# A change to a kernel

A Trainium2 kernel in raw Bass. Each change is traced through the code before it is run; then its result is given, and at the end why.

## The inputs

From the reference program:

~~~python
D_MODEL = 1024
BATCH = 1
SEQ = 1024
DEPTH = 1
DEC_BATCH = 8
DEC_SEQ = 1
PAST_LEN = 1024
PAGE_SIZE = 128
M_HEADS = 4
M_DQK = 64
M_DV = 128
M_CHUNK = 64
GATE_CAP = 15.0
N_HEADS = 8
N_KV = 2
HEAD_DIM = 64
HPG = N_HEADS // N_KV
CMP_BLOCK = 32
SEL_BLOCK = 64
TOP_K = 16
WINDOW = 512
Q_BLOCK = 128
ROPE_DIM = HEAD_DIM // 4
ROPE_THETA = 500000.0
D_FF = ((8 * D_MODEL // 3 + 255) // 256) * 256
EPS = 1e-6
NEG = -1e30
MQK = M_HEADS * M_DQK
MV = M_HEADS * M_DV
NQ = N_HEADS * HEAD_DIM
NKV = N_KV * HEAD_DIM
SPLITS = (('mq', MQK), ('mk', MQK), ('mv', MV), ('mo', MV), ('mi', M_HEADS), ('mf', M_HEADS),
          ('nq', NQ), ('nkv', 6 * NKV), ('ng', 3 * N_HEADS), ('ga', D_MODEL), ('gb', D_MODEL))
D_IN = sum(n for _, n in SPLITS)
kernel_name = 'hybrid_mlstm_nsa_decode_step'
~~~

The reference program's inputs, by name, type and shape:

~~~text
x_prompt: float32 [1, 1024, 1024]
x_sample: float32 [8, 1, 1024]
c_prompt: float32 [1, 1024]
c_sample: float32 [8, 1024]
cache_cmp_kv: float32 [1, 80, 128, 2, 2, 64]
cache_slc_kv: float32 [1, 80, 128, 2, 2, 64]
cache_win_kv: float32 [1, 8, 512, 2, 2, 64]
state_mlstm_C: float32 [1, 8, 4, 64, 128]
state_mlstm_n: float32 [1, 8, 4, 64]
state_mlstm_m: float32 [1, 8, 4]
page_table: int32 [8, 8]
g_pre_mix: float32 [1, 1024]
g_post_mix: float32 [1, 1024]
g_pre_ffn: float32 [1, 1024]
g_post_ffn: float32 [1, 1024]
w_ada: float32 [1, 1024, 6144]
b_ada: float32 [1, 6144]
w_in: float32 [1, 1024, 4896]
b_in: float32 [1, 4896]
mlstm_norm_w: float32 [1, 512]
w_cmp_k: float32 [1, 32, 64]
w_cmp_v: float32 [1, 32, 64]
w_proj_a: float32 [1, 512, 1024]
w_proj_b: float32 [1, 512, 1024]
w_out: float32 [1, 1024, 1024]
w_up: float32 [1, 1024, 5632]
w_down: float32 [1, 2816, 1024]
~~~

## The kernel

This version passes the check below. Parts that the changes do not touch are left out, as marked.

~~~python
from contextlib import ExitStack
import itertools
import numpy as np
import concourse.bass as bass
from concourse import mybir
ALU = mybir.AluOpType
ACT = mybir.ActivationFunctionType
AX = mybir.AxisListType
F32 = mybir.dt.float32
FR = mybir.dt.float32r
I32 = mybir.dt.int32
P = 128
D = 1024
KD = D // P
SEQ = 1024
NT = SEQ // P
NS = 8
TOK = SEQ + NS
TG = TOK // 3
MH, DQK, DV = 4, 64, 128
NH, NKV, HD = 8, 2, 64
HPG = NH // NKV
CAP = 15.0
CMP, SEL, WIN = 32, 64, 512
PAST, PAGE = 1024, 128
NPAGE = PAST // PAGE
NCMP = SEQ // CMP
DFF = 2816
KF = DFF // P
# ... lines 30 to 32 left out
C_NQ, C_KV, C_NG, C_GA, C_GB, D_IN = 1544, 2056, 2824, 2848, 3872, 4896
MIX = C_GA
PA = C_NQ // 4
# ... lines 36 to 42 stand in the diff
    parts = {}
    parts["ident"] = np.eye(P)
    parts["causal_st"] = np.where(p[:, None] <= p[None, :], 0.0, NEG)
# ... lines 46 to 52 left out
    half = HD // 8
# ... lines 54 to 59 left out
    parts["ssin"] = np.broadcast_to(np.sin(sang), (P, half))
    r = np.arange(P)
    parts["own_new"] = np.where((r[:, None] // NH) == np.arange(NS)[None, :], 0.0, NEG)
# ... lines 63 to 68 stand in the diff
    for k, v in parts.items():
        at[k] = (n, n + v.shape[1])
        n += v.shape[1]
    return np.concatenate([v.astype(np.float32) for v in parts.values()], axis=1), at
CONST, CAT = constants()
class Tally:
    def __init__(self, sem):
        self.sem, self.base, self.n, self.trip, self.per = sem, 0, 0, None, 0
# ... lines 77 to 79 left out
    def end(self, trips):
        assert self.n == self.per, f"{self.sem.name}: per trip {self.n}, not {self.per}"
# ... lines 82 to 86 left out
def build(nc, t, outs):
    (y_prompt, y_sample, cmp_prompt, slc_prompt, win_prompt, C_prompt, n_prompt, m_prompt,
     cmp_sample, slc_sample, win_sample, C_sample, n_sample, m_sample) = outs
    with ExitStack() as ctx:
        def sb(name, shape, dt=F32):
            return ctx.enter_context(nc.sbuf_tensor(name, shape, dt))
        def sem(name):
            return ctx.enter_context(nc.semaphore(name))
        ps = ctx.enter_context(nc.psum_tensor("ps", [P, 8, 512], F32))
        const = sb("const", [P, CONST.shape[1]])
        def cst(name, rows=P):
            return const[0:rows, CAT[name][0]:CAT[name][1]]
        ident = cst("ident")
# ... lines 100 to 107 left out
        ones = sb("ones", [P, P])
# ... lines 109 to 113 left out
        xn, hT, arena = (place[n] for n in ("xn_", "hT_", "arena_"))
        def fr(name, within, at, *shape):
            return nc.alloc_sbuf_tensor_at(name, [P, *shape], FR, offset=place[within] + 4 * at)
        def room(at, *shape, rows=P):
            n = int(np.prod(shape))
            assert at + n <= ARENA, (at, shape)
            v = arena[0:rows, at:at + n]
            if len(shape) == 2:
                v = v.rearrange("p (a b) -> p a b", a=shape[0])
            if len(shape) == 3:
                v = v.rearrange("p (a b c) -> p a b c", a=shape[0], b=shape[1])
            return v
# ... lines 126 to 137 left out
            return modrow[(2 if c >= NC1 else 0) + c % 2]
        def ada_banks(c):
# ... lines 140 to 145 stand in the diff
        at = NT * MIX + MIX
        yaT = room(at, MH, TOK)
        at += MH * TOK
# ... lines 149 to 192 left out
        def span_of(k):
            i = k // 2
            lo = max(0, i - WIN // P) if k % 2 == 0 else 0
# ... lines 196 to 236 left out
        SR = NS * NH
# ... lines 238 to 253 left out
        hv = take(32, DV)
        assert at <= 37984, at
        at = 37984
        sgm = [take(P, TG) for _ in range(2)]
        hmo, hw = take(32, DV), take(32, DV)
# ... lines 259 to 264 stand in the diff
        scr = {n: nc.dram_tensor(f"scratch_{n}", [NS, w], F32, kind="Internal").ap()
               for n, w in (("q", 256), ("k", 256), ("v", 512), ("o", 512), ("i", MH), ("f", MH), ("g", 3 * NH))}
# ... lines 267 to 279 left out
        KN = (KD, KF)
        slots = [[("arena", x) for x in (20544, 35936, 33888)], [("hT", s * 2048) for s in range(4)]]
        rw_raw = [[room(x, D) for _, x in slots[0]], [hT[:, :, :].rearrange("p a b -> p (a b)")[:, x:x + D] for _, x in slots[1]]]
        rw_lo = [[fr(f"rw_lo{r}{j}", w, x, D) for j, (w, x) in enumerate(slots[r])] for r in range(2)]
        rw_hi = [[fr(f"rw_hi{r}{j}", w, x + D, D) for j, (w, x) in enumerate(slots[r])] for r in range(2)]
        RW = (3, 4)
        ra_hi = [[fr(f"ra_hi{r}{j}", "arena", (22592, 22704)[r] + j * 768, 384) for j in range(3)] for r in range(2)]
        ra_lo = [[fr(f"ra_lo{r}{j}", "arena", (22592, 22704)[r] + j * 768 + 384, 384) for j in range(3)] for r in range(2)]
# ... lines 288 to 304 left out
        s_cT, s_vT, s_cS = sem("cT_ps"), sem("vT_ps"), sem("cT_silu")
        s_modps, s_mod, s_ss, s_ms, s_sd = (
            sem(n) for n in ("mod_ps", "mod", "ss", "meansq", "std"))
        s_xn, s_xT, s_xT_act, s_xT_dve = (sem(n) for n in ("xn", "xT", "xT_act", "xT_dve"))
        s_sT, s_sh = sem("sampleT"), sem("sample_h")
        s_wmix = [sem(f"wmix{s}") for s in range(2)]
        s_mixps, s_mix = sem("mix_ps"), sem("mix")
        s_rope, s_rows = sem("rope"), sem("rows_out")
        s_gate, s_tanh, s_gabs, s_gln, s_gRps, s_gR, s_rowps, s_rowsb, s_colps, s_bR = (
            sem(n) for n in ("gate", "tanh", "gabs", "gln", "gR_ps", "gR", "row_ps", "row_sb", "col_ps", "bR"))
        s_gexp, s_tokps, s_tok = sem("gexp"), sem("tok_ps"), sem("tok")
        s_ones, s_stage, s_qkps, s_qTs, s_kTs, s_zps, s_arg, s_we, s_Sps, s_w, s_st, s_h, s_C = (
            sem(n) for n in ("ones", "stage", "qk_ps", "qT", "kT", "z_ps", "w_arg", "w_exp", "S_ps", "w", "state_ps", "h", "C"))
        s_kvps, s_kvT, s_wc, s_cw, s_cps, s_cT2, s_gts = (
            sem(n) for n in ("kv_ps", "kvT", "w_cmp", "cmp_weighted", "cmp_ps", "cmpT", "gates"))
        s_S, s_max, s_exp, s_rec, s_scaled, s_cscaled, s_pv, s_comb = (
            sem(n) for n in ("att_S", "att_max", "att_exp", "att_sum_inv", "att_scaled", "att_cmp_scaled", "att_pv", "att_O_taken"))
        s_pt, s_ev = [sem("pt_A"), sem("pt_B")], [sem("ev_A"), sem("ev_B")]
        s_yb = sem("ybT_sample")
        s_scr, s_scrg, s_smp, s_newwin = sem("scratch"), sem("scratch_gates"), sem("sample_in"), sem("new_win")
# ... lines 325 to 334 stand in the diff
            return s_mgps, 4 * (max(u for u, unit in enumerate(mg_units) if unit[2] == load) + 1)
# ... lines 336 to 338 left out
        def values_landed(b):
# ... lines 340 to 347 stand in the diff
        s_upps, s_upact, s_updve, s_upused = sem("up_ps"), sem("up_act"), sem("up_dve"), sem("up_used")
        s_mo, s_y, s_yT, s_ya, s_ya2, s_hsd = sem("mo_sig"), sem("y"), sem("yT_ps"), sem("yaT"), sem("yaT_act"), sem("h_std")
        s_dve, s_act, s_pool = sem("dve_steps"), sem("act_steps"), sem("pool_steps")
        KVB, YTB = (0, 1, 3, 5), (6, 7, 2, 4)
        def freed(eng, rnd, step):
            g, k = divmod(step, KN[rnd])
            if k < KN[rnd] - 1:
                eng.wait_ge(s_rused, (0, 3 * (KN[0] - 1))[rnd] + g * (KN[rnd] - 1) + k + 1)
            else:
                eng.wait_ge(s_yps, 9 * rnd + 3 * (g + 1))
# ... lines 358 to 390 left out
        s_hsplit, s_whi, s_wlo = sem("h_split"), sem("w_hi"), sem("w_lo")
        @block.sync
        def _(sp):
# ... lines 394 to 406 left out
            def load_ada(c):
                dst, landed, _ = ada_chunk(c)
                if c >= 3:
                    sp.wait_ge(s_ada_used, {3: 1, 4: 2}.get(c, c))
# ... lines 411 to 417 stand in the diff
                    sp.dma_start(wmixB[j % 2][:, :, 0:B_HI[j - 4] - B_LO[j - 4]], w_in[:, :, B_LO[j - 4]:B_HI[j - 4]])\
# ... lines 419 to 421 left out
            sp.dma_start(bmix, t["b_in"][:, 0:MIX].partition_broadcast(P)).then_inc(s_vrow, 16)
# ... lines 423 to 515 left out
            def load_merge(load):
                w, (landed, _) = mg_weights(load), mg_landed(load)
                cols = slice((load % KD) * P, (load % KD + 1) * P)
# ... lines 519 to 564 left out
            def load_x(rnd, n):
                if n < NT:
                    x, dst = (t["x_prompt"][0], x1_dram)[rnd][n * P:(n + 1) * P, :], xr[rnd][n % 3]
                else:
                    x, dst = (t["x_sample"][:, 0, :], x1s_dram)[rnd], xr[rnd][n % 3][0:NS, :]
                sp.dma_start(dst, x).then_inc(s_xr[n % 3], 16)
            def store(rnd, n):
                if rnd == 0:
                    sp.wait_ge(s_out, n + 1)
                    dst, src = (x1_dram[n * P:(n + 1) * P, :], yt[0][n % 4]) if n < NT else (x1s_dram, yt[0][n % 4][0:NS, :])
                    sp.dma_start(dst, src).then_inc(s_stored[n % 3], 16)
                else:
                    sp.wait_ge(s_out, 9 + n + 1)
                    dst, src = ((y_prompt[0, n * P:(n + 1) * P, :], xr[1][n % 3]) if n < NT
# ... lines 579 to 637 left out
        @block.gpsimd
        def _(pool):
# ... lines 640 to 646 stand in the diff
            pool.wait_ge(s_ones, 2)
            pool.wait_ge(s_tok, 1)
# ... lines 649 to 689 left out
            def split_a(rnd, step):
                nonlocal pools
                g, k = divmod(step, KN[rnd])
                src = (merT, aT)[rnd]
                n = 384 if g < 2 else 264
                cols = slice(g * 384, g * 384 + n)
# ... lines 696 to 702 left out
                if step >= 3:
                    freed(pool, rnd, step - 3)
# ... lines 705 to 714 stand in the diff
                if n < NT:
                    pool.wait_ge(s_hTa, n + 1)
# ... lines 717 to 720 left out
                nc.gpsimd.tensor_copy(h_hi[:, :, cols], raw).then_inc(s_pool, 1)
                pool.wait_ge(s_pool, pools)
                nc.gpsimd.tensor_tensor(h_lo[:, :, cols], raw, h_hi[:, :, cols], ALU.subtract).then_inc(s_hsplit, 1)
# ... lines 724 to 738 left out
        def _(act):
# ... lines 740 to 788 left out
            nc.scalar.activation(gts, Pm[:, :, C_NG:C_NG + 24], ACT.Sigmoid).then_inc(s_gts, 1)
            for j in range(4):
                act.wait_ge(s_kvps, j + 1)
                if j == 0:
# ... lines 793 to 799 stand in the diff
                  .then_inc(s_ya2, 1)
            def att_exp(t):
# ... lines 802 to 804 left out
                if k is None:
# ... lines 806 to 808 left out
                    nc.scalar.activation(pc.rearrange("p i e c -> p e i c"),
                                         sp_[:, 256:768].rearrange("p (e i c) -> p e i c", e=2, c=NCMP), ACT.Exp).then_inc(s_exp, 1)
# ... lines 811 to 835 left out
            def samples_act(n):
# ... lines 837 to 861 left out
                if n == 22:
                    act.wait_ge(s_softm, 3)
                    nc.scalar.activation(Ssl, Ssl, ACT.Exp, bias=small[:, 1:2], accum_out=small[:, 5:6]).then_inc(s_softe, 1)
                if n == 24:
                    act.wait_ge(s_sPT, 1)
                    nc.scalar.activation(PTs[:, 0, :], ps[:, 4, :], ACT.Copy).then_inc(s_sPTe, 1)
            def rows_hi(rnd, step):
                act.wait_ge(*rw_count(rnd, step))
                nc.scalar.activation(rw_hi[rnd][step % RW[rnd]][:, :], rw_raw[rnd][step % RW[rnd]], ACT.Copy).then_inc(s_rhi, 1)
            samples_act(0)
            for u, (m, q, load) in enumerate(mg_units):
# ... lines 873 to 880 left out
                if 18 <= u < 21:
# ... lines 882 to 888 stand in the diff
                            act.wait_ge(s_stored[j], 16 * (n // 3))
                        act.wait_ge(s_xn2, n - 3)
                    else:
                        act.wait_ge(s_out, 9 + n - 3)
                nc.scalar.activation(yt[rnd][n % 4][0:r, :], ps[0:r, b:b + 2, :].rearrange("p b c -> p (b c)"), ACT.Square,
                                     accum_out=ss[0:r, n:n + 1]).then_inc(s_ytsq, 1)
# ... lines 895 to 897 left out
            def x1_sq(n):
                r = P if n < NT else NS
                act.wait_ge(s_out, n + 1)
                if n:
                    act.wait_ge(s_ss2, n)
                nc.scalar.activation(junk[0:r, :], yt[0][n % 4][0:r, :], ACT.Square, accum_out=ss[0:r, n:n + 1]).then_inc(s_ss2, 1)
# ... lines 904 to 974 left out
        def _(dve):
            own = Tally(s_dve)
            def step(ins):
                ins.then_inc(s_dve, 1)
                own.n += 1
                dve.wait_ge(s_dve, own.value())
# ... lines 981 to 1027 left out
            sT = ps[:, 4, 0:64].rearrange("p (k c) -> p k c", c=NS)
            step(nc.vector.tensor_tensor(hT[:, :, SEQ:TOK], sT, sc1[:, :, 1:9], ALU.mult))
# ... lines 1030 to 1060 stand in the diff
                    if lead:
                        v = pm[:, :, lo:lo + heads * HD].rearrange("p t (h d) -> p t h d", d=HD)
# ... lines 1063 to 1141 left out
            def m_back(c):
# ... lines 1143 to 1145 left out
                for h in range(MH):
                    src = ps[0:DQK, 7, h * (DV + 1):(h + 1) * (DV + 1)] if h < 3 else ps[0:DQK, 6, 2 * (DV + 1):3 * (DV + 1)]
# ... lines 1148 to 1162 left out
            for c in range(NT - 1):
                m_front(c + 1, (c + 1) % 2)
                mix_take()
                m_back(c)
                mix_take()
# ... lines 1168 to 1173 stand in the diff
            for c in range(NT):
                step(nc.vector.tensor_tensor(wexp, H4[:, c], H4[:, c], ALU.mult))
                step(nc.vector.tensor_reduce(hn[:, c * MH:(c + 1) * MH], wexp, AX.X, ALU.add))
                if c % 2:
                    mix_take()
            nc.vector.tensor_scalar(hn, hn, 1.0 / DV, EPS, ALU.mult, ALU.add).then_inc(s_h, 1)
            rope(P, Pm, [NT], KV_HEADS)
            dve.sem_inc(s_rope, 1)
            dve.wait_ge(s_hsd, 1)
            step(nc.vector.reciprocal(hn, hn))
            dve.wait_ge(s_mo, 1)
            for c in range(NT):
# ... lines 1186 to 1188 left out
                nc.vector.tensor_tensor(Pm[:, c, 512:1024], Pm[:, c, 512:1024], Pm[:, c, C_MO:C_MO + 512], ALU.mult).then_inc(s_y, 1)
                if c % 2:
                    mix_take()
                if c in (3, 5):
                    dve.wait_ge(s_kvps, c - 2)
                    dve.wait_ge(s_scrg, 32)
                    key_rows(nc.vector.tensor_copy, c - 3, (0,)).then_inc(s_kvT, 1)
            rope(P, Pm, [NT], ((C_NQ, NH),))
            dve.sem_inc(s_rope, 1)
            dve.wait_ge(s_cps, 1)
            for half in range(2):
                for g in range(NKV):
                    nc.vector.tensor_copy(kcdup[half * HD:(half + 1) * HD, g, :], ps[g * HD:(g + 1) * HD, 7, 0:NCMP])
# ... lines 1202 to 1209 left out
            def att_max(t):
# ... lines 1211 to 1221 left out
                kind, i, lo, nb = span_of(k)
# ... lines 1223 to 1261 left out
            def samples_dve(n):
                if n == 0:
                    dve.wait_ge(s_smp, 16 * 33)
                    for x in (sg, hg):
# ... lines 1266 to 1268 left out
                        step(nc.vector.tensor_tensor(x[:, 5:6], x[:, 6:7], x[:, 3:4], ALU.subtract))
                        step(nc.vector.memset(x[:, 6:8], 0.0))
                    nc.vector.tensor_copy(hg[:, 7:8], hg[:, 3:4]).then_inc(s_cg, 1)
# ... lines 1272 to 1278 stand in the diff
                                                HD ** -0.5, None, ALU.mult)
                    step(nc.vector.tensor_copy(knT, ps[:, 5, 64:80].rearrange("p (a b) -> p a b", a=2)))
                    dve.sem_inc(s_Qall, 1)
                if n == 2:
# ... lines 1283 to 1287 left out
                    nc.vector.tensor_reduce(sW[:, DV:DV + 2], hsum, AX.X, ALU.add).then_inc(s_sWd, 1)
                if n == 3:
                    dve.wait_ge(s_sWp, 1)
# ... lines 1291 to 1304 left out
                if n == 4:
# ... lines 1306 to 1312 left out
                    dve.sem_inc(s_sCn, 1)
                if n == 6:
# ... lines 1315 to 1324 left out
                    nc.vector.tensor_scalar(hg[:, 9:10], hg[:, 9:10], 1.0 / DV, EPS, ALU.mult, ALU.add).then_inc(s_sh2, 1)
                if n == 8:
                    dve.wait_ge(s_shd, 2)
                    step(nc.vector.reciprocal(hg[:, 9:10], hg[:, 9:10]))
                    step(nc.vector.tensor_scalar(hv, hv, hg[:, 9:10], None, ALU.mult))
# ... lines 1330 to 1336 stand in the diff
                    nc.vector.tensor_copy(Scm, ps[0:SR, 3, 64:64 + NCMP])
                    step(nc.vector.tensor_copy(Swn[:, 0:WIN], ps[0:SR, 2, :]))
                    nc.vector.tensor_tensor(Swn[:, WIN:], ps[0:SR, 3, 8:16], cst("own_new", SR), ALU.add)
                    nc.vector.tensor_tensor(Ssl[:, PAST:], ps[0:SR, 3, 0:8], cst("own_new", SR), ALU.add)
                    step(nc.vector.memset(Swn[:, 0:1], NEG))
                    nc.vector.tensor_reduce(small[:, 0:1], Scm, AX.X, ALU.max, negate=True).then_inc(s_softm, 1)
                    nc.vector.tensor_reduce(small[:, 2:3], Swn, AX.X, ALU.max, negate=True).then_inc(s_softm, 1)
                    step(nc.vector.memset(zrow, 0.0))
                if n == 20:
                    dve.wait_ge(s_softe, 1)
# ... lines 1347 to 1353 stand in the diff
                                                        ALU.is_equal, ALU.mult))
# ... lines 1355 to 1361 left out
                    nc.vector.tensor_reduce(small[:, 1:2], Ssl, AX.X, ALU.max, negate=True).then_inc(s_softm, 1)
                if n == 23:
                    dve.wait_ge(s_softe, 3)
# ... lines 1365 to 1369 left out
                    dve.sem_inc(s_soft, 1)
                if n == 24:
                    dve.wait_ge(s_sPT, 1)
                    nc.vector.tensor_copy(PTw[:, 0:256], ps[:, 5, 0:256])
# ... lines 1374 to 1380 stand in the diff
                                                    ps[g * HD:(g + 1) * HD, 0, h:SR:NH])
                    ins.then_inc(s_yb, 1)
            def rows_lo(rnd, step):
                dve.wait_ge(s_rhi, (0, 3 * KD)[rnd] + step + 1)
                nc.vector.tensor_tensor(rw_lo[rnd][step % RW[rnd]][:, :], rw_raw[rnd][step % RW[rnd]],
                                        rw_hi[rnd][step % RW[rnd]][:, :], ALU.subtract).then_inc(s_rlo, 1)
            samples_dve(0)
            for u, (m, q, load) in enumerate(mg_units):
# ... lines 1389 to 1394 left out
                nc.vector.tensor_tensor(merT[:, m, q * TG:(q + 1) * TG], sgm[0], sgm[1], ALU.add).then_inc(s_mgdve, 1)
# ... lines 1396 to 1402 left out
            def G_copy(rnd, samples):
                dve.wait_ge(s_Gps, 2 * rnd + 1 + samples)
                if samples:
                    src, dst = ps[0:NS, 6:8, :], Gsm[rnd]
                else:
                    src, dst = ps[:, 6:8, :], Gp[rnd]
                step(nc.vector.tensor_copy(dst, src.rearrange("p b c -> p (b c)")))
                dve.sem_inc(s_Gsb, 1)
            def take_y(rnd, n):
                r, G = (P, Gp[rnd]) if n < NT else (NS, Gsm[rnd])
                b = 2 * (n % 3)
# ... lines 1414 to 1419 stand in the diff
                dve.wait_ge(s_sd, count)
                step(nc.vector.reciprocal(rstd[:, 3 * g:3 * g + 3], rstd[:, 3 * g:3 * g + 3]))
            def add_x(rnd, n):
                r = P if n < NT else NS
                dve.wait_ge(s_xr[n % 3], 16 * (3 * rnd + n // 3 + 1))
                dve.wait_ge(s_ytdve, 9 * rnd + n + 1)
                x, y = xr[rnd][n % 3][0:r, :], yt[rnd][n % 4][0:r, :]
                nc.vector.scalar_tensor_tensor(x if rnd else y, y, rstd[0:r, n:n + 1], x, ALU.mult, ALU.add)\
                  .then_inc(s_out, 1)
# ... lines 1429 to 1478 left out
            def w_lo(place, count):
# ... lines 1480 to 1485 stand in the diff
            mean_sq(2)
# ... lines 1487 to 1496 left out
            nc.vector.tensor_tensor(h_lo[:, :, 7 * P:8 * P], hraw[1], h_hi[:, :, 7 * P:8 * P], ALU.subtract).then_inc(s_hsplit, 1)
            dve.wait_ge(s_sT, 2)
            step(nc.vector.tensor_tensor(hraw_s, ps[:, 6, 0:64].rearrange("p (k c) -> p k c", c=NS), sc2[:, :, 1:9], ALU.mult))
            nc.vector.tensor_tensor(hraw_s, hraw_s, modT[:, 24:32, 1:9], ALU.add).then_inc(s_sh, 1)
# ... lines 1501 to 1517 left out
            for g in range(3):
                for k in range(KF):
# ... lines 1520 to 1534 left out
                        inverse(8 + g - 1, g - 1)
# ... lines 1536 to 1541 stand in the diff
            inverse(10, 2)
            for n in groups3[2]:
                add_x(1, n)
        @block.tensor
        def _(pe):
# ... lines 1547 to 1551 left out
            nc.tensor.transpose(ps[:, 6, 0:96], vrows, ident[0:96, 0:96]).then_inc(s_vT, 1)
# ... lines 1553 to 1587 left out
            for k in range(KD):
                ins = nc.tensor.transpose(ps[:, 4, k * NS:(k + 1) * NS], xn[0:NS, 0, k * P:(k + 1) * P], ident[0:NS, 0:NS])
            ins.then_inc(s_sT, 1)
# ... lines 1591 to 1623 stand in the diff
            nc.tensor.transpose(ps[0:32, 5, 0:P], gi[:, 0:32], ident)
            nc.tensor.transpose(ps[0:32, 5, P:2 * P], lf[:, 0:32], ident).then_inc(s_gRps, 1)
# ... lines 1626 to 1628 left out
            nc.tensor.transpose(ps[0:1, 5, 32:64], bR[:, P - 1:P], ident[0:32, 0:32]).then_inc(s_rowps, 1)
# ... lines 1630 to 1632 left out
            nc.tensor.transpose(ps[0:32, 6, 1:2], row[:, 4, :], ident[0:1, 0:1]).then_inc(s_colps, 1)
# ... lines 1634 to 1637 left out
            nc.tensor.matmul(ps[:, 5, P:P + 32], ones[0:1, :], row[:, 5, :], start=True, stop=True).then_inc(s_tokps, 1)
# ... lines 1639 to 1684 left out
            for c in range(NT - 1):
# ... lines 1686 to 1688 left out
                m_back(c, c % 2)
                mix_unit()
# ... lines 1691 to 1696 stand in the diff
                for b in range(4):
                    ins = nc.tensor.transpose(ps[:, KVB[j], b * P:(b + 1) * P], Pm[:, (j % 2) * 4 + b, lo:lo + P], ident)
# ... lines 1699 to 1714 left out
            for tile in range(NT):
                ins = nc.tensor.matmul(ps[0:NCMP, 7, 64:64 + NKV * HD], cst("block")[:, 28 - 4 * tile:60 - 4 * tile],
# ... lines 1717 to 1723 stand in the diff
                    pe.wait_ge(s_cT2, 2)
                if c >= 4:
# ... lines 1726 to 1735 left out
            def att_q(j):
                lo = C_NQ + 2 * j * HD
# ... lines 1738 to 1743 left out
            def att_S(t):
                j, k, e = items[t]
                g, bank = j // 2, 2 * (t % 2)
# ... lines 1747 to 1756 left out
                kind, i, lo, nb = span_of(k)
                w = nb * P // 2
                for x in range(2):
                    rows, first = slice(x * HD, (x + 1) * HD), lo * P + x * w
                    cols = slice(512 - w, 512) if x == 0 else slice(0, w)
# ... lines 1762 to 1779 left out
            def att_PV(t):
                j, k, _ = items[t]
                kind, i, lo, nb = span_of(k)
# ... lines 1783 to 1812 left out
            def samples_pe(n):
                if n == 1:
                    for h in range(NH):
                        nc.tensor.transpose(ps[0:HD, 5, h * NS:(h + 1) * NS], Ps[:, C_NQ + h * HD:C_NQ + (h + 1) * HD], ident[0:NS, 0:NS])
# ... lines 1817 to 1823 stand in the diff
                        nc.tensor.matmul(ps[0:SR, 3, j * NS:(j + 1) * NS], Qall.rearrange("p b h -> p (b h)"), knT[:, j, :],
                                         start=True, stop=True)
                    pe.wait_ge(s_sWd, 1)
                    nc.tensor.matmul(ps[0:32, 3, 288:288 + DV + 2], cst("quarter"), sW, start=True, stop=True).then_inc(s_sWp, 1)
                if 5 <= n <= 19 and n % 2:
                    scores(n // 2 - 2)
                if 3 <= n <= 18 and n % 2:
                    b = (n - 3) // 2
                    pe.wait_ge(*keys_landed(b))
                    if n == 11:
                        pe.wait_ge(s_sya, 1)
# ... lines 1835 to 1837 left out
                if 3 <= n <= 18 and n % 2 == 0:
                    b, s = (n - 4) // 2, (n - 4) // 2 % 2
                    pe.wait_ge(s_pga, 2 * b + 1)
                    for j in range(WIN // P):
                        nc.tensor.transpose(ps[:, 4, j * P:(j + 1) * P], pg_win[s][:, j, :], ident)
                    pe.wait_ge(s_cmul, b + 1)
# ... lines 1844 to 1850 stand in the diff
                    for j in range(NPAGE):
                        ins = nc.tensor.matmul(ps[0:NCMP, 5, 64:64 + P], cst("block")[:, 28 - 4 * j:60 - 4 * j],
                                               pg_cmp[s][:, j, P:2 * P], start=(j == 0), stop=(j == NPAGE - 1))
# ... lines 1854 to 1860 stand in the diff
                        nc.tensor.transpose(ps[:, 4, j * SR:(j + 1) * SR], Ssl[:, j * P:(j + 1) * P], ident[0:SR, 0:SR])
                    for j in range(WIN // P):
# ... lines 1863 to 1865 left out
                    nc.tensor.transpose(ps[0:NS, 5, 384:448], Swn[:, WIN:], ident[0:SR, 0:SR]).then_inc(s_sPT, 1)
                if n == 25:
                    pe.wait_ge(s_sPTe, 2)
# ... lines 1869 to 1874 left out
                if 25 <= n <= 32:
# ... lines 1876 to 1881 left out
                    for j in range(WIN // P):
                        ins = nc.tensor.matmul(out, pv_win[v][:, j, :], PTw[:, j * SR + b * NH:j * SR + (b + 1) * NH],
# ... lines 1884 to 1890 stand in the diff
                pe.wait_ge(s_pgd, 2 * b + 2)
# ... lines 1892 to 1895 left out
                nc.tensor.matmul(ps[0:SR, 3, 64:64 + NCMP], Q2, ckT, start=first, stop=last).then_inc(s_free, 1)
                if last:
                    pe.wait_ge(s_free, NS)
                    pe.sem_inc(s_soft, 1)
# ... lines 1900 to 1906 left out
            for u, (m, q, load) in enumerate(mg_units):
# ... lines 1908 to 1915 left out
                if u == 16:
                    pe.wait_ge(s_yb, 1)
                    pe.wait_ge(s_sya, 1)
# ... lines 1919 to 1932 left out
            def rows_step(rnd, step):
                g, k = divmod(step, KN[rnd])
                pe.wait_ge(s_ra, (0, 3 * KD)[rnd] + step + 1)
                pe.wait_ge(s_rlo, (0, 3 * KD)[rnd] + step + 1)
                a, w = step % 3, step % RW[rnd]
# ... lines 1938 to 1943 stand in the diff
                        out = ps[:, 2 * j + half, :]
                        nc.tensor.matmul(out, ra_hi[rnd][a][:, rows], rw_hi[rnd][w][:, cols], start=(k == 0), stop=False)
                        nc.tensor.matmul(out, ra_lo[rnd][a][:, rows], rw_hi[rnd][w][:, cols], start=False, stop=False)
                        ins = nc.tensor.matmul(out, ra_hi[rnd][a][:, rows], rw_lo[rnd][w][:, cols], start=False, stop=(k == KN[rnd] - 1))
                    if k == KN[rnd] - 1:
                        ins.then_inc(s_yps, 1)
# ... lines 1950 to 2043 left out
~~~

## The check

Each version is built for the chip and then run in the instruction-level simulator with its race detector on. The run must end, and the outputs must be finite and agree with the reference within bounds. A version can fail by a data race, a semaphore race, a deadlock, NaN or inf, wrong values, a read of memory that it has not written, or a refusal by the build. The simulator fills memory that was never written with NaN and refuses most reads of bytes that still belong to an earlier tile.

## Change 1, to the kernel above

~~~diff
--- before.py
+++ after.py
@@ -36,7 +36,9 @@
 BW = 261
 B_LO = [max(MIX - BW * (j + 1), C_NQ) for j in range(5)]
 B_HI = [MIX - BW * j for j in range(5)]
-NB = 45
+A_SEQ = (0, 1, 8, 2, 3, 9, 4, 5, 6, 7)
+B_SEQ = (8, 0, 1, 9, 2, 3, 4, 5, 6, 7)
+NA, NB = 40, 50
 ARENA = 39150
 def constants():
     p = np.arange(P)
@@ -63,6 +65,7 @@
     parts["same_group"] = ((r[:, None] // HPG) == (r[None, :] // HPG))[:, :64] * 1.0
     parts["blk"] = np.broadcast_to(np.arange(16.0), (P, 16))
     parts["pick"] = (((r[:, None] % 32) == np.arange(16)[None, :]) & (np.arange(16)[None, :] < 9)) * 1.0
+    parts["pick_mix"] = ((r[:, None] % 32) - 24 == np.arange(NS)[None, :]) * 1.0
     parts["quarter"] = ((r[:, None] // 4) == np.arange(32)[None, :]) * 1.0
     parts["onehot"] = np.broadcast_to(np.eye(NS).reshape(1, NS * NS), (P, NS * NS))
     at, n = {}, 0
@@ -140,6 +143,7 @@
             return (4 + c, 4) if c < NC1 else (5, 6)
         Pm = room(0, NT, MIX)
         Ps = room(NT * MIX, MIX, rows=NS)
+        Ps4 = room(NT * MIX, MIX)
         bmix = room(NT * MIX + MIX, MIX)
         wmix = [room(NT * MIX + 2 * MIX + s * KD * PA, KD, PA) for s in range(2)]
         wmixB = [room(NT * MIX + 2 * MIX + s * KD * BW, KD, BW) for s in range(2)]
@@ -259,6 +263,7 @@
         Scm, pcm = take(SR, NCMP), take(SR, NCMP)
         imp, msk, small = take(SR, 16), take(SR, 16), take(SR, 16)
         zrow = take(1, 64)
+        ylo = room(37984, D, rows=NS)
         sT_, sC = room(1800, DQ, DV), room(6 * TOK, DQ, DV)
         x1_dram = nc.dram_tensor("x1", [SEQ, D], F32, kind="Internal").ap()
         x1s_dram = nc.dram_tensor("x1_samples", [NS, D], F32, kind="Internal").ap()
@@ -325,10 +330,11 @@
         s_ldk, s_ldv = [sem("pages_k0"), sem("pages_k1")], [sem("pages_v0"), sem("pages_v1")]
         s_free, s_cmul, s_pgps, s_pga, s_pgd, s_qp = (
             sem(n) for n in ("pages_used", "pages_weighted", "pages_T", "pages_act", "pages_dve", "q_padded"))
-        s_Qps, s_Qall, s_soft, s_softm, s_softe, s_impps, s_sPT, s_sPTe, s_Osum = (
-            sem(n) for n in ("Q_ps", "Q_all", "soft", "soft_max", "soft_exp", "imp_ps", "sPT_ps", "sPT", "sample_O"))
-        s_cg, s_cge, s_sWd, s_sWp, s_sh2, s_shd, s_sCn, s_syT, s_sya = (
-            sem(n) for n in ("sm_gate", "sm_exp", "sm_W", "sm_W_ps", "sm_h", "sm_std", "sm_C", "sm_yT", "sm_ya"))
+        s_sps, s_Qall, s_soft, s_softm, s_softe, s_sPT, s_sPTe = (
+            sem(n) for n in ("samples_ps", "Q_all", "soft", "soft_max", "soft_exp", "sPT_ps", "sPT"))
+        s_cg, s_cge, s_sWd, s_sWp, s_sh2, s_shd, s_sCn, s_sya = (
+            sem(n) for n in ("sm_gate", "sm_exp", "sm_W", "sm_W_ps", "sm_h", "sm_std", "sm_C", "sm_ya"))
+        SP_Q, SP_Y, SP_IMP, SP_O = 1, 2, 3, 4
         s_wmg, s_wl = ([sem(f"{n}{j}") for j in range(2)] for n in ("wmerge", "w_up"))
         s_mgps, s_mgact, s_mgmul, s_mgdve = (sem(n) for n in ("merge_ps", "merge_sig", "merge_mul", "merge_dve"))
         def mg_done(load):
@@ -340,8 +346,8 @@
             return s_vld[b % 4], (1088 if b % 2 == 0 else 0) + 144 * (b // 4 + 1)
         s_rw = [sem(f"rows_w{j}") for j in range(4)]
         s_rhi, s_rlo, s_ra, s_rused = sem("rows_w_hi"), sem("rows_w_lo"), sem("rows_a"), sem("rows_used")
-        s_yps, s_ytsq, s_ytdve, s_out, s_ss2 = (
-            sem(n) for n in ("y_ps", "y_sq", "y_taken", "rows_ready", "ss_x1"))
+        s_yps, s_ytsq, s_ytdve, s_out, s_ss2, s_ylo = (
+            sem(n) for n in ("y_ps", "y_sq", "y_taken", "rows_ready", "ss_x1", "y_low"))
         s_xr, s_stored = ([sem(f"{n}{j}") for j in range(3)] for n in ("x_tile", "rows_stored"))
         s_diag, s_Gps, s_Gsb = sem("diag"), sem("G_ps"), sem("G_sb")
         s_xn2, s_hT, s_hTa, s_hTd = sem("xn_ffn"), sem("hT_ps"), sem("hT_act"), sem("hT_dve")
@@ -411,7 +417,7 @@
                 sp.dma_start(dst, w_ada[:, :, c * 512:(c + 1) * 512]).then_inc(landed, 16)
             def load_mix(j):
                 if j >= 2:
-                    sp.wait_ge(s_mixps, 9 * (j - 1))
+                    sp.wait_ge(s_mixps, 10 * (j - 1))
                 if j < 4:
                     sp.dma_start(wmix[j % 2], w_in[:, :, j * PA:(j + 1) * PA]).then_inc(s_wmix[j % 2], 16)
                 else:
@@ -640,7 +646,7 @@
             nc.gpsimd.memset(cT, 0.0)
             nc.gpsimd.memset(ones[:, :], 1.0).then_inc(s_ones, 1)
             pool.wait_ge(s_ones, 1)
-            pool.wait_ge(s_mix, 4 + 36)
+            pool.wait_ge(s_mix, 4 + NA)
             for s in range(2):
                 ins = nc.gpsimd.memset(vone[s], 1.0)
             ins.then_inc(s_ones, 1)
@@ -705,10 +711,13 @@
                 elif rnd:
                     pool.wait_ge(s_upused, KF)
                 pools += 1
-                nc.gpsimd.tensor_copy(ra_hi[rnd][step % 3][:, 0:n], src[:, k, cols]).then_inc(s_pool, 1)
+                hi, lo = ra_hi[rnd][step % 3], ra_lo[rnd][step % 3]
+                nc.gpsimd.tensor_copy(hi[:, 0:n], src[:, k, cols]).then_inc(s_pool, 1)
                 pool.wait_ge(s_pool, pools)
-                nc.gpsimd.tensor_tensor(ra_lo[rnd][step % 3][:, 0:n], src[:, k, cols], ra_hi[rnd][step % 3][:, 0:n], ALU.subtract)\
-                  .then_inc(s_ra, 1)
+                if g == 2:
+                    nc.gpsimd.tensor_tensor(hi[:, 288:296], src[:, k, SEQ:TOK], hi[:, 256:264], ALU.subtract)
+                    n, cols = 256, slice(768, SEQ)
+                nc.gpsimd.tensor_tensor(lo[:, 0:n], src[:, k, cols], hi[:, 0:n], ALU.subtract).then_inc(s_ra, 1)
             def split_h(n):
                 nonlocal pools
                 cols, raw = (slice(n * P, (n + 1) * P), hraw[n % 2]) if n < NT else (slice(SEQ, TOK), hraw_s)
@@ -793,7 +802,7 @@
                     act.wait_ge(s_scrg, 32)
                 ins = key_rows(nc.scalar.copy, j, range(NKV) if j % 2 else (1,))
                 ins.then_inc(s_kvT, 1)
-            act.wait_ge(s_mix, 4 + 36 + NB)
+            act.wait_ge(s_mix, 4 + NA + NB)
             for c in range(1, NT, 2):
                 act.wait_ge(s_yT, c + 1)
                 nc.scalar.activation(yaT[:, :, c * P:(c + 1) * P], ps[:, YTB[c % 4], :].rearrange("p (h t) -> p h t", h=MH), ACT.Copy)\
@@ -882,7 +891,7 @@
                     rows_hi(0, u - 18)
             def rows_sq(rnd, n):
                 r, b = (P if n < NT else NS), 2 * (n % 3)
-                act.wait_ge(s_yps, 9 * rnd + n + 1)
+                act.wait_ge(*((s_yps, 9 * rnd + n + 1) if n < NT else (s_ylo, rnd + 1)))
                 if n >= 4:
                     if rnd == 0:
                         for j in ((n - 4,) if n < 6 else range(3)):
@@ -1030,31 +1039,35 @@
             nc.vector.tensor_tensor(hT[:, :, SEQ:TOK], hT[:, :, SEQ:TOK], modT[:, 0:8, 1:9], ALU.add).then_inc(s_sh, 1)
             dve.sem_inc(s_mix, 4)
             dve.wait_ge(s_vrow, 96 + 16)
-            for u in range(36):
-                j, n = divmod(u, 9)
-                cols = slice(j * PA, (j + 1) * PA)
-                rows, dst = (P, Pm[:, n, cols]) if n < NT else (NS, Ps[:, cols])
+            def take_mix(n, bank, cols):
+                width = cols.stop - cols.start
+                if n < NT:
+                    ins = nc.vector.tensor_tensor(Pm[:, n, cols], ps[:, bank, 0:width], bmix[:, cols], ALU.add)
+                elif n == NT:
+                    ins = nc.vector.tensor_copy(Ps4[:, cols], ps[:, bank, 0:width])
+                else:
+                    ins = nc.vector.tensor_tensor(Ps[:, cols], ps[0:NS, bank, 0:width], bmix[0:NS, cols], ALU.add)
+                ins.then_inc(s_mix, 1)
+            for u in range(NA):
+                j, n = u // 10, A_SEQ[u % 10]
                 dve.wait_ge(s_mixps, u + 1)
-                nc.vector.tensor_tensor(dst, ps[0:rows, n % 4 if n < NT else 4, 0:PA], bmix[0:rows, cols], ALU.add).then_inc(s_mix, 1)
+                take_mix(n, n % 4 if n < NT else (4, 7)[n - NT], slice(j * PA, (j + 1) * PA))
                 if u % 4 == 3 and u < 32:
                     ada_take(NC1 + u // 4)
-                if u % 4 == 0 and u >= 4:
+                if u % 4 == 0 and 4 <= u <= 32:
                     c = NC1 + u // 4 - 1
                     ins = mod_take(c, c + 1)
             step(ins)
             nc.vector.scalar_tensor_tensor(sc2[:, :, :], modT[:, 32:40, :], 1.0, feat(72), ALU.add, ALU.mult)
             nc.vector.tensor_tensor(gg1[:, :, :], modT[:, 16:24, :], feat(80), ALU.mult)
             step(nc.vector.tensor_tensor(gg2[:, :, :], modT[:, 40:48, :], feat(88), ALU.mult))
-            dve.wait_ge(s_mix, 4 + 36)
+            dve.wait_ge(s_mix, 4 + NA)
             taken = itertools.count()
             def mix_take():
                 v = next(taken)
-                j, n = divmod(v, 9)
-                w = B_HI[j] - B_LO[j]
-                cols = slice(B_LO[j], B_HI[j])
-                rows, dst = (P, Pm[:, n, cols]) if n < NT else (NS, Ps[:, cols])
-                dve.wait_ge(s_mixps, 36 + v + 1)
-                nc.vector.tensor_tensor(dst, ps[0:rows, 2 + 2 * (v % 2), 0:w], bmix[0:rows, cols], ALU.add).then_inc(s_mix, 1)
+                j = v // 10
+                dve.wait_ge(s_mixps, NA + v + 1)
+                take_mix(B_SEQ[v % 10], 2 + 2 * (v % 2), slice(B_LO[j], B_HI[j]))
             def rope(rows, pm, lead, which):
                 for lo, heads in which:
                     h8 = heads * 8
@@ -1168,6 +1181,8 @@
                 mix_take()
                 m_weights(c + 1, (c + 1) % 2)
                 mix_take()
+                if c < 5:
+                    mix_take()
             m_back(NT - 1)
             dve.wait_ge(s_h, NT + 1)
             H4 = Pm[:, :, 512:1024].rearrange("p t (h v) -> p t h v", v=DV)
@@ -1272,7 +1287,7 @@
                     step(nc.vector.tensor_scalar(sq, sq, DQK ** -0.5, None, ALU.mult))
                     step(nc.vector.memset(Qall, 0.0))
                 if n == 1:
-                    dve.wait_ge(s_Qps, 1)
+                    dve.wait_ge(s_sps, SP_Q)
                     for g in range(NKV):
                         nc.vector.tensor_scalar(Qall[g * HD:(g + 1) * HD, :, g * HPG:(g + 1) * HPG].rearrange("p b h -> p h b"),
                                                 ps[0:HD, 5, g * HPG * NS:(g + 1) * HPG * NS].rearrange("p (h b) -> p h b", b=NS),
@@ -1330,7 +1345,7 @@
                     step(nc.vector.tensor_tensor(hv, hv, hw, ALU.mult))
                     nc.vector.tensor_tensor(hv, hv, hmo, ALU.mult).then_inc(s_sh2, 1)
                 if n == 10:
-                    dve.wait_ge(s_syT, 1)
+                    dve.wait_ge(s_sps, SP_Y)
                     nc.vector.tensor_copy(yaT[:, :, SEQ:TOK], ps[:, 5, 256:288].rearrange("p (b h) -> p h b", h=MH)).then_inc(s_sya, 1)
                 if n == 19:
                     dve.wait_ge(s_soft, 1)
@@ -1347,7 +1362,7 @@
                     step(nc.vector.reciprocal(small[:, 8:9], small[:, 4:5]))
                     nc.vector.tensor_scalar(pcm, Scm, small[:, 8:9], None, ALU.mult).then_inc(s_soft, 1)
                 if n == 22:
-                    dve.wait_ge(s_impps, 1)
+                    dve.wait_ge(s_sps, SP_IMP)
                     step(nc.vector.tensor_reduce(imp, ps[0:SR, 4, 0:NCMP].rearrange("p (k r) -> p k r", r=2), AX.X, ALU.add))
                     step(nc.vector.tensor_reduce(small[:, 9:10], imp[:, 1:16], AX.X, ALU.min))
                     step(nc.vector.scalar_tensor_tensor(imp[:, 1:16], imp[:, 1:16], small[:, 9:10], cst("blk", SR)[:, 1:16],
@@ -1374,7 +1389,7 @@
                     nc.vector.tensor_copy(PTw[0:NCMP, 256:320], ps[0:NCMP, 5, 256:320])
                     nc.vector.tensor_copy(PTw[0:NS, 320:448], ps[0:NS, 5, 320:448]).then_inc(s_sPTe, 1)
                 if n == 32:
-                    dve.wait_ge(s_Osum, 1)
+                    dve.wait_ge(s_sps, SP_O)
                     for h in range(NH):
                         g, odd = h // HPG, h % 2
                         ins = nc.vector.tensor_copy(ybT[odd * HD:(odd + 1) * HD, h // 2, SEQ:TOK],
@@ -1414,6 +1429,11 @@
                 dve.wait_ge(s_ytsq, 9 * rnd + n + 1)
                 nc.vector.tensor_tensor(yt[rnd][n % 4][0:r, :], ps[0:r, b:b + 2, :].rearrange("p b c -> p (b c)"), G, ALU.mult)\
                   .then_inc(s_ytdve, 1)
+            def low_y(rnd):
+                dve.wait_ge(s_yps, 9 * rnd + 9)
+                step(nc.vector.tensor_copy(ylo, ps[32:32 + NS, 4:6, :].rearrange("p b c -> p (b c)")))
+                both = ps[0:NS, 4:6, :].rearrange("p b c -> p (b c)")
+                nc.vector.tensor_tensor(both, both, ylo, ALU.add).then_inc(s_ylo, 1)
             def mean_sq(g):
                 nc.vector.tensor_scalar(rstd[:, 3 * g:3 * g + 3], ss[:, 3 * g:3 * g + 3], 1.0 / D, EPS, ALU.mult, ALU.add).then_inc(s_ms, 1)
             def inverse(count, g):
@@ -1480,6 +1500,7 @@
                 dve.wait_ge(s_whi, count)
                 nc.vector.tensor_tensor(wup_lo[place][:, :, :], wup[place], wup_hi[place][:, :, :], ALU.subtract).then_inc(s_wlo, 1)
             w_lo(2, 1)
+            low_y(0)
             mine = groups3[2]
             for n in mine:
                 take_y(0, n)
@@ -1536,6 +1557,7 @@
                     if k == 2:
                         add_x(1, groups3[g - 1][1])
                         add_x(1, groups3[g - 1][2])
+            low_y(1)
             for n in groups3[2]:
                 take_y(1, n)
             mean_sq(2)
@@ -1591,33 +1613,45 @@
             pe.wait_ge(s_xT_act, NT)
             pe.wait_ge(s_xT_dve, NT)
             pe.wait_ge(s_sh, 1)
-            for u in range(36):
-                j, n = divmod(u, 9)
+            def mix_products(bank, n, w, width):
+                if n < NT:
+                    for k in range(KD):
+                        ins = nc.tensor.matmul(ps[:, bank, 0:width], hT[:, k, n * P:(n + 1) * P], w[:, k, 0:width],
+                                               start=(k == 0), stop=(k == KD - 1))
+                else:
+                    for k in range(KD):
+                        x = 32 * (k % 4)
+                        ins = nc.tensor.matmul(ps[x:x + 32, bank, 0:width], hT[:, k, TOK - 32:TOK], w[:, k, 0:width],
+                                               start=(k < 4), stop=(k >= 4))
+                ins.then_inc(s_mixps, 1)
+            def mix_sum(bank, cols):
+                nc.tensor.matmul(ps[0:NS, bank, 0:cols.stop - cols.start], cst("pick_mix"), Ps4[:, cols], start=True, stop=True)\
+                  .then_inc(s_mixps, 1)
+            for u in range(NA):
+                j, n = u // 10, A_SEQ[u % 10]
                 if n == 0:
                     pe.wait_ge(s_wmix[j % 2], 16 * (j // 2 + 1))
-                pe.wait_ge(s_mix, u + 1)
-                rows = P if n < NT else NS
-                for k in range(KD):
-                    ins = nc.tensor.matmul(ps[0:rows, n % 4 if n < NT else 4, 0:PA], hT[:, k, n * P:n * P + rows], wmix[j % 2][:, k, :],
-                                           start=(k == 0), stop=(k == KD - 1))
-                ins.then_inc(s_mixps, 1)
+                if n == 9:
+                    pe.wait_ge(s_mix, 4 + 10 * j + A_SEQ.index(8) + 1)
+                    mix_sum(7, slice(j * PA, (j + 1) * PA))
+                else:
+                    pe.wait_ge(s_mix, u + 1)
+                    mix_products(n % 4 if n < NT else 4, n, wmix[j % 2], PA)
                 if u % 4 == 3 and u < 32:
                     ada(NC1 + u // 4)
-                if u % 4 == 0 and u >= 4:
+                if u % 4 == 0 and 4 <= u <= 32:
                     mod(NC1 + u // 4 - 1)
             mixed = itertools.count()
             def mix_unit():
                 v = next(mixed)
-                j, n = divmod(v, 9)
-                w = B_HI[j] - B_LO[j]
-                if n == 0:
+                j, n = v // 10, B_SEQ[v % 10]
+                if n == 8:
                     pe.wait_ge(s_wmix[j % 2], 16 * (2 + j // 2 + 1))
-                pe.wait_ge(s_mix, 4 + 36 + v - 1)
-                rows = P if n < NT else NS
-                for k in range(KD):
-                    ins = nc.tensor.matmul(ps[0:rows, 2 + 2 * (v % 2), 0:w], hT[:, k, n * P:n * P + rows], wmixB[j % 2][:, k, 0:w],
-                                           start=(k == 0), stop=(k == KD - 1))
-                ins.then_inc(s_mixps, 1)
+                pe.wait_ge(s_mix, 4 + NA + v - 1)
+                if n == 9:
+                    mix_sum(2 + 2 * (v % 2), slice(B_LO[j], B_HI[j]))
+                else:
+                    mix_products(2 + 2 * (v % 2), n, wmixB[j % 2], B_HI[j] - B_LO[j])
             mix_unit()
             mix_unit()
             pe.wait_ge(s_gate, 2)
@@ -1691,6 +1725,8 @@
                 mix_unit()
                 m_scores(c + 1, (c + 1) % 2)
                 mix_unit()
+                if c < 5:
+                    mix_unit()
             m_back(NT - 1, 1)
             def keys_T(j):
                 lo = C_KV + (256, 512)[j // 2]
@@ -1717,7 +1753,7 @@
                                        vcw[:, tile, :], start=(tile == 0), stop=(tile == NT - 1))
             ins.then_inc(s_cps, 1)
             mix_unit()
-            pe.wait_ge(s_mix, 4 + 36 + NB)
+            pe.wait_ge(s_mix, 4 + NA + NB)
             for c in range(NT):
                 pe.wait_ge(s_y, c + 1)
                 if c == 1:
@@ -1817,7 +1853,7 @@
                     for j in range(2):
                         lo = C_KV + 256 * (j + 1)
                         ins = nc.tensor.transpose(ps[:, 5, 64 + j * NS:64 + (j + 1) * NS], Ps[:, lo:lo + P], ident[0:NS, 0:NS])
-                    ins.then_inc(s_Qps, 1)
+                    ins.then_inc(s_sps, 1)
                 if n == 3:
                     pe.wait_ge(s_Qall, 1)
                     for j in range(2):
@@ -1844,7 +1880,7 @@
                     pe.wait_ge(s_pgd, 2 * b + 1)
                     if n == 10:
                         pe.wait_ge(s_sh2, 2)
-                        nc.tensor.transpose(ps[:, 5, 256:288], hv, ident[0:32, 0:32]).then_inc(s_syT, 1)
+                        nc.tensor.transpose(ps[:, 5, 256:288], hv, ident[0:32, 0:32]).then_inc(s_sps, 1)
                     for j in range(NPAGE):
                         nc.tensor.matmul(ps[:, 5, 4 * j:4 * j + 4], pg_cmp[s][:, j, 0:P], cst("block")[:, 28:32],
                                          start=True, stop=True)
@@ -1854,7 +1890,7 @@
                     ins.then_inc(s_pgps, 1)
                 if n == 22:
                     pe.wait_ge(s_soft, 2)
-                    nc.tensor.matmul(ps[0:SR, 4, 0:NCMP], cst("same_group", SR), pcm, start=True, stop=True).then_inc(s_impps, 1)
+                    nc.tensor.matmul(ps[0:SR, 4, 0:NCMP], cst("same_group", SR), pcm, start=True, stop=True).then_inc(s_sps, 1)
                 if n == 24:
                     pe.wait_ge(s_soft, 3)
                     for j in range(NPAGE):
@@ -1884,7 +1920,7 @@
                                                start=False, stop=False, skip_group_check=True)
                     ins.then_inc(s_free, 1)
                 if n == 32:
-                    nc.tensor.matmul(ps[:, 0, 0:SR], ones[0:1, :], zrow[:, 0:SR], start=False, stop=True).then_inc(s_Osum, 1)
+                    nc.tensor.matmul(ps[:, 0, 0:SR], ones[0:1, :], zrow[:, 0:SR], start=False, stop=True).then_inc(s_sps, 1)
             def scores(b):
                 first, last = b == 0, b == NS - 1
                 pe.wait_ge(s_pga, 2 * b + 2)
@@ -1938,6 +1974,15 @@
                 for j, n in enumerate(groups3[g]):
                     if k == 0 and g:
                         pe.wait_ge(s_ytdve, 9 * rnd + n - 2)
+                    if n == NT:
+                        for half in range(2):
+                            for x, part in enumerate((rw_hi, rw_lo)):
+                                ins = nc.tensor.matmul(ps[0:40, 4 + half, :], ra_hi[rnd][a][:, 256:296],
+                                                       part[rnd][w][:, half * 512:(half + 1) * 512],
+                                                       start=(k == 0 and x == 0), stop=(k == KN[rnd] - 1 and x == 1))
+                        if k == KN[rnd] - 1:
+                            ins.then_inc(s_yps, 1)
+                        continue
                     rows = slice(j * P, (j + 1) * P)
                     for half in range(2):
                         cols = slice(half * 512, (half + 1) * 512)
~~~

### Trace

1. Hunks in order.
- Constants: `A_SEQ`, `B_SEQ`, `NA, NB = 40, 50`; constant `pick_mix`.
- `Ps4`: 128-row view over the columns of `Ps`. `ylo` at arena 37984, 8 rows × 1024.
- Four semaphores merged into `s_sps`; `s_ylo` added.
- `load_mix` waits `10 * (j - 1)`; `s_mix` waits use `NA`, `NB`.
- `split_a`: for g == 2 the sample low part goes to `hi[:, 288:296]`; `lo` shrinks to 256 columns.
- `rows_sq` waits `s_ylo` for n = 8.
- DVE: `take_mix`, five more `mix_take`, `low_y`.
- PE: `mix_products`, `mix_sum` (bank 7 in phase A), five more `mix_unit`, a 40-row sample matmul into banks 4, 5.

2. Counts. Old calls of `mix_unit` and `mix_take` numbered 45; `if c < 5` adds 5 on each side, giving 50 = `NB`. Each unit increments `s_mixps` once and each take `s_mix` once. `load_mix(j)` overwrites the buffer of group j−2, whose units end at 10(j−1): j = 2 waits 10, j = 8 waits 70. `ada` and `mod` trips remain u = 3..31 and 4..32. The counts agree.

3. Phase A banks. `pe.wait_ge(s_mix, u + 1)` with the offset 4 means takes 0..u−4 are done. Banks by position: 0, 1, 4, 2, 3, 7, 0, 1, 2, 3. Reuse distances: bank 0 at positions 0, 6, 10 (4); bank 1 at 7, 11 (4); bank 2 at 3, 8, 13; bank 3 at 4, 9, 14; bank 4 every 10. All are at least 4. For n = 9, j = 0, the wait is 4 + 0 + 2 + 1 = 7: takes 0..2, including the copy into `Ps4`. For j = 3 it is 37, take 32, again that copy. The previous read of bank 7 (take 10j−5) is covered as well.

4. Is bank 7 free in phase A? `ada_banks(c)` gives (5, 6) for c ≥ NC1, and (4+c, 4) earlier, which may reach 7 only for early chunks. Those feed `modT`, used by the DVE line incrementing `s_sh`, which PE waits on before the loop. The bank used by `mod` is left out. Later, `m_back` uses bank 7; the first `mix_unit` waits `s_mix` ≥ 4+40+0−1 = 43 (takes 0..38), covering the last bank-7 take, u = 35.

5. Column-tiled products. k = 0..3 write quadrants 0..3 with `start=True`; k = 4..7 accumulate. The Trainium skill, "PSUM — Partial Sum Buffer", states that a first matmul clears bits only on the quadrants it writes and that groups in different quadrants of a bank are independent. Output start partitions 0/32/64/96 are the permitted column tiles; all use row tile 0. `hT[:, k, 1000:1032]` puts samples at rows 24..31; `pick_mix[r, s]` = 1 where r % 32 − 24 = s, so `mix_sum` adds four partial sums. All 128 rows of `Ps4[:, cols]` are written by the copy from fully written PSUM, with finite values. Both operands are fp32 SBUF.

6. `Ps4` aliases `Ps` on rows 0..7. Order per column range: copy, PE read in `mix_sum`, DVE write to `Ps` after `s_mixps` of that sum. Is an earlier `Ps` result overwritten by a later copy? A ranges tile 0..1544; B ranges are 2587:2848, 2326:2587, 2065:2326, 1804:2065, 1544:1804, all disjoint. Rows 0..7 hold partial sums only until the n = 9 take.

7. Phase B. The wait `4 + NA + v − 1` means B takes 0..v−2 done. Banks alternate 2, 4, so reuse at distance 2 is covered. n = 9 sits at position 3: takes up to position 1 are done, including the n = 8 copy at position 0. The weight wait moved to n == 8, first of each group. At v = 0 (bank 2), last A use was u = 38, covered by 43; v = 1 (bank 4) waits 44.

8. Does the shifted schedule delay data behind an unchanged reader? Before, group ends fell at v = 8, 17, 26, 35, 44. Call position p after the loop held old unit p and now holds p+5. Prompt tile 7 of group 3 was unit 34, now 39; of group 4 was 43, now 49 against old position 44 → 49. So group 4's tile 7 moves one call later, to the final call; old tile i at 36+i maps to position 41+i, while new indices are 41, 42, 44, 45, … 49: tiles 2..7 arrive one call later. Group 4 holds columns 1544:1804 (queries), read by `rope(P, Pm, [NT], ((C_NQ, NH),))`. DVE calls: the `hn` loop has 4 and the `s_y` loop 4, the last at c = 7, all before that rope. The final take thus precedes it in order, as the old sample take did; the wait inside `rope` is left out. Group 3 (1804:2065, touching KV columns 2056:2065) ends at v = 39; at least the eight takes 42..49 lie in those two loops, so KV rope follows take 45. Groups 0..2 end at 29, earlier in call position than before (26+4 = 30).

9. Deadlock from the extra calls? Both engines insert them at the end of trip c, after `m_scores` / `m_weights`. PE unit v needs take v−2, DVE take v needs unit v; the pairing in position is kept, so no cycle forms. `act.wait_ge(s_mix, 94)` and PE's are met by the last take.

10. `s_sps`. PE increments in n order: 1 (Q), 10 (Y), 22 (IMP), 32 (O), matching 1..4. The Trainium skill, "TensorE: Matmul & The Clock Gate", states matmuls complete in program order, so each value has one meaning.

11. `split_a`, g = 2. The copy fills `hi[:, 0:264]`, then `pool.wait_ge(s_pool, pools)`. The new subtract reads `hi[:, 256:264]` and writes 288:296, disjoint from the next instruction's reads of 0:256, on the same partitions per core. `s_ra` rides on the last instruction. PE reads `hi[:, 256:296]`; columns 264:288 were written in g = 0, 1 steps (n = 384) on every slot, finite, and give ignored rows 8..31. `freed` still guards the slot: the last instruction of each step increments as before.

12. Sample matmul. n = 8 is j = 2, banks 4, 5 (b = 2·(8 % 3) = 4). Rows 0..7 = hi·(w_hi + w_lo), rows 32..39 = lo·(w_hi + w_lo). Start only at k = 0, x = 0, per bank. `s_ytdve` ≥ 6 frees n = 5's banks before `continue`'s block. At non-last k, `ins` remains the last matmul for the left-out `s_rused` increment. `s_yps` still gets 9 per round.

13. `low_y`. It waits `s_yps` ≥ 9·rnd + 9; `step` orders the copy before the add. The add has one PSUM input and writes fp32. ACT reads banks 4, 5 only after `s_ylo`; n = 6, 7 use banks 0..3. `take_y(8)` waits `s_ytsq`, after ACT. `low_y` needs nothing from later DVE work. The copy from partition 32 to 0 mirrors quadrant shifts on 8 partitions, start 32 being quadrant-aligned.

14. `ylo` covers arena 37984..39008, under 39150, over `sgm`, `hmo`, `hw`, `Scm` and small tiles, last used in the merge phase. PE's row matmuls depend on `merT`, so `s_yps` ≥ 9 follows those uses. Slot 35936 + 2048 ends at 37984 exactly. Other tenants of this range are left out. `const` grows 32 bytes. Semaphores fall by two net.

15. No fault follows from the printed lines. The riskiest new accesses are bank 7 in phase A and the `Ps4`/`Ps` alias, closed by `pe.wait_ge(s_mix, 4 + 10 * j + A_SEQ.index(8) + 1)` and `dve.wait_ge(s_mixps, u + 1)`. The forecast is a pass.

Verdict before the run: it passes the check (chance of passing: 66 in 100).

### Result

The version failed with a data race.

~~~text
RaceCondition: Single-core race (core 0)
READ(arena) without proper synchronization with prior op WRITE(arena) which is DVE instruction #383, but this READ is only synchronized with DVE instructions through #381.
Prior Instruction I-5787 : DVE TensorTensor wait:S[mix_ps]>=90 out=[dt.float32@arena_set+21480:[[39150, 128], [1, 260]]] in=[dt.float32@ps_set+2048:[[4096, 128], [1, 260]], dt.float32@arena_set+27176:[[39150, 128], [1, 260]]] op=AluOpType.add  update:S[mix]++1
Current Instruction I-5788 : DVE TensorTensor out=[dt.float32@xn_set:[[2048, 128], [1, 512]]] in=[dt.float32@arena_set+1544:[[39150, 128], [2848, 8], [64, 8], [1, 8]], dt.float32@const_set+1084:[[1436, 128], [8, 8], [0, 8], [1, 8]]] op=AluOpType.mult 
~~~

## Trying a fix

The WRITE is DVE `TensorTensor` I-5787, waiting `mix_ps`>=90. That is 40+49+1, so it is take v=49, and 21480 = 7*2848+1544 is prompt tile 7 of group 4. The READ is I-5788, the first multiply of `rope(P, Pm, [NT], ((C_NQ, NH),))`, over all eight tiles from 1544. The READ is ordered only through DVE #381, the WRITE is #383. `B_SEQ` ends with tile 7, where the old order ended with the sample rows, which this rope does not read. Program order on one engine does not make the write visible. A repair must await the last take's `s_mix` increment, 4+NA+NB, before this rope. The KV rope follows take 45, whose columns it does not read, and group 3 ended at take 39, which the `step` waits of the `hn` loop cover, so one wait suffices.

~~~diff
--- before.py
+++ after.py
@@ -1209,4 +1209,5 @@
                     dve.wait_ge(s_scrg, 32)
                     key_rows(nc.vector.tensor_copy, c - 3, (0,)).then_inc(s_kvT, 1)
+            dve.wait_ge(s_mix, 4 + NA + NB)
             rope(P, Pm, [NT], ((C_NQ, NH),))
             dve.sem_inc(s_rope, 1)
~~~

The wait asks for 94, which take 49 reaches, and that take stands before the wait on the same engine, so no deadlock arises. It orders the tile 7 write before every query rope read. PE and ACT already wait for the same count. The remaining risk is a fault hidden until now: the tenants of `ylo`, the 40-row sample product and `low_y` all run later, partly beside left-out lines. That keeps the chance below certain. Chance of passing: 80 in 100.

The patched version passed the check.

The run confirms that this wait closes the reported race and that the check finds no second fault behind it; the patched version was not run on a chip. The patch cures the fault: the count of 94 includes the last take's own increment. It keeps every part of the change. The try says that a repair must await this count, which is too strict: an order of `B_SEQ` whose last take writes columns or rows that this rope does not read could also serve, but only with a wait that covers the tile 7 take, or an explicit drain, before the rope, and the lines that would hold one are left out.

## Why change 1 failed

The rule that decides the case comes from the Trainium skill, "VectorE: DVE Perf Modes": a same-engine read-after-write needs a semaphore, and stale reads were measured on trn2. Whether this read, which reaches tile 7 only after 448 elements, would be stale on a chip is not run.

Before the change tile 7 was taken at c = 5, ahead of later waits, likely `step` calls in left-out lines.

The trace in hindsight. Step 8 reached the place and let it go: "The final take thus precedes it in order, as the old sample take did; the wait inside `rope` is left out." It assumed that issue order on VectorE orders a write before a read, and that the old final take was comparable, although it had itself identified the columns of group 4 as those this rope reads.

The printed code showed the gap: `take_mix` ends in `then_inc(s_mix, 1)` without `step`, the call at c = 7 is the last statement run in the loop, and no wait on `s_mix` is printed between that call and the rope. Step 15 then dropped this open point, claiming "No fault follows from the printed lines". The patched version adds just that wait.

To carry over. When a change reorders interleaved VectorE takes, list what every take writes that stands between each reader and the last wait that covers the takes before it. If one of them overlaps the read, require a semaphore wait that covers that take, or an explicit drain, since issue order on the same engine does not protect the read.
